# Skip the second down-projection block of an expert by its token count, with a per-expert fill table; move small routing buffers past the mixer

A Trainium2 kernel in raw Bass, reviewed for correctness before it was run.

## The reference

~~~python
import functools
import jax
import jax.numpy as jnp
from jax import lax
import numpy as np
D_MODEL = 1024
BATCH = 1
SEQ = 1024
DEPTH = 1
DEC_BATCH = 8
DEC_SEQ = 8
PAST_LEN = 8192
PAGE_SIZE = 128
N_Q_HEADS = 8
N_KV_HEADS = 2
HEAD_DIM = 64
GQA_GROUP = N_Q_HEADS // N_KV_HEADS
ATT_WIDTH = N_Q_HEADS * HEAD_DIM
KV_WIDTH = N_KV_HEADS * HEAD_DIM
WINDOW = 128
ROPE_THETA = 500000.0
ROT_DIM = HEAD_DIM // 4
POOL_WINDOWS = (2, 4, 8, 16)
POOL_GROUPS = 4
POOL_WIDTH = D_MODEL - ATT_WIDTH
POOL_GROUP_DIM = POOL_WIDTH // POOL_GROUPS
POOL_STATE = 15
MIX_WIDTH = ATT_WIDTH + POOL_WIDTH
IN_WIDTH = ATT_WIDTH + 2 * KV_WIDTH + POOL_WIDTH
N_EXPERTS = 64
TOP_K = 8
N_EXPERT_GROUPS = 8
TOPK_GROUPS = 4
D_EXPERT = 256
D_SHARED = 256
ROUTED_SCALE = 2.5
EXPERT_BLOCK = 128
PLE_DIM = 256
EPS = 1e-6
kernel_name = 'hymba_swa_sink_pool_moe_ple_step'
def rmsnorm(x, g):
    xf = x.astype(jnp.float32)
    y = xf * lax.rsqrt(jnp.mean(xf * xf, axis=-1, keepdims=True) + EPS)
    return (y * g.astype(jnp.float32)).astype(x.dtype)
def swiglu(x, w_gate, w_up, w_down):
    return (jax.nn.silu(x @ w_gate) * (x @ w_up)) @ w_down
def partial_rope(x, pos):
    half = ROT_DIM // 2
    inv = ROPE_THETA ** (-jnp.arange(half, dtype=jnp.float32) * 2.0 / ROT_DIM)
    ang = pos.astype(jnp.float32)[:, None] * inv[None, :]
    cos = jnp.cos(ang)[:, None, :]
    sin = jnp.sin(ang)[:, None, :]
    xr = x[..., :ROT_DIM].astype(jnp.float32)
    x1, x2 = xr[..., :half], xr[..., half:]
    rot = jnp.concatenate([x1 * cos - x2 * sin, x2 * cos + x1 * sin], axis=-1)
    return jnp.concatenate([rot.astype(x.dtype), x[..., ROT_DIM:]], axis=-1)
def sink_attention(q, k, v, mask, sinks):
    s = jnp.einsum('...qhgd,...khd->...hgqk', q.astype(jnp.float32), k.astype(jnp.float32)) * (HEAD_DIM ** -0.5)
    s = jnp.where(mask[..., None, None, :, :], s, -jnp.inf)
    sink = sinks.astype(jnp.float32).reshape(N_KV_HEADS, GQA_GROUP)[:, :, None, None]
    m = jnp.maximum(jnp.max(s, axis=-1, keepdims=True), sink)
    e = jnp.exp(s - m)
    p = e / (jnp.sum(e, axis=-1, keepdims=True) + jnp.exp(sink - m))
    o = jnp.einsum('...hgqk,...khd->...qhgd', p, v.astype(jnp.float32))
    return o.astype(q.dtype)
def attend_prompt(q, k, v, sinks):
    B, S = q.shape[:2]
    nb = S // WINDOW
    qb = q.reshape(B, nb, WINDOW, N_KV_HEADS, GQA_GROUP, HEAD_DIM)
    kb = k.reshape(B, nb, WINDOW, N_KV_HEADS, HEAD_DIM)
    vb = v.reshape(B, nb, WINDOW, N_KV_HEADS, HEAD_DIM)
    kk = jnp.concatenate([jnp.concatenate([jnp.zeros_like(kb[:, :1]), kb[:, :-1]], axis=1), kb], axis=2)
    vv = jnp.concatenate([jnp.concatenate([jnp.zeros_like(vb[:, :1]), vb[:, :-1]], axis=1), vb], axis=2)
    qpos = jnp.arange(S, dtype=jnp.int32).reshape(nb, WINDOW)
    kpos = qpos[:, :1] - WINDOW + jnp.arange(2 * WINDOW, dtype=jnp.int32)[None, :]
    diff = qpos[:, :, None] - kpos[:, None, :]
    mask = (diff >= 0) & (diff <= WINDOW) & (kpos[:, None, :] >= 0)
    o = sink_attention(qb, kk, vv, mask, sinks)
    return o.reshape(B, S, ATT_WIDTH), k[:, -WINDOW:], v[:, -WINDOW:]
def attend_sample(q, k, v, sinks, k_cache, v_cache, q_pos):
    B, S = q.shape[:2]
    C = k_cache.shape[1]
    kk = jnp.concatenate([k_cache.astype(k.dtype), k], axis=1)
    vv = jnp.concatenate([v_cache.astype(v.dtype), v], axis=1)
    kpos = jnp.concatenate([q_pos[0] - C + jnp.arange(C, dtype=jnp.int32), q_pos])
    diff = q_pos[:, None] - kpos[None, :]
    mask = (diff >= 0) & (diff <= WINDOW) & (kpos[None, :] >= 0)
    o = sink_attention(q, kk, vv, mask, sinks)
    return o.reshape(B, S, ATT_WIDTH), kk[:, -C:], vv[:, -C:]
def pool_mix(u_ext, q_pos, w_pool, pool_scale):
    B, n = u_ext.shape[0], q_pos.shape[0]
    f = u_ext.astype(jnp.float32)
    cs = jnp.concatenate([jnp.zeros_like(f[:, :1]), jnp.cumsum(f, axis=1)], axis=1)
    hi = cs[:, POOL_STATE + 1:]
    parts = []
    for g, w in enumerate(POOL_WINDOWS):
        c0, c1 = g * POOL_GROUP_DIM, (g + 1) * POOL_GROUP_DIM
        lo = cs[:, POOL_STATE + 1 - w:POOL_STATE + 1 - w + n, c0:c1]
        count = jnp.minimum(q_pos + 1, w).astype(jnp.float32)[:, None]
        parts.append((hi[..., c0:c1] - lo) / count)
    d = (jnp.concatenate(parts, axis=-1) - f[:, POOL_STATE:]).reshape(B, n, POOL_GROUPS, POOL_GROUP_DIM)
    y = jnp.einsum('bsgc,gcd->bsgd', d, w_pool.astype(jnp.float32)).reshape(B, n, POOL_WIDTH)
    return (y * pool_scale.astype(jnp.float32)).astype(u_ext.dtype)
def routed_experts(xf, idx, wts, w_gate, w_up, w_down):
    T, D = xf.shape
    A = T * TOP_K
    n_blocks = -(-A // EXPERT_BLOCK) + N_EXPERTS
    flat_e = idx.reshape(A).astype(jnp.int32)
    flat_tok = jnp.repeat(jnp.arange(T, dtype=jnp.int32), TOP_K)
    flat_w = wts.reshape(A)
    order = jnp.argsort(flat_e)
    e_sorted = flat_e[order]
    counts = jnp.bincount(flat_e, length=N_EXPERTS).astype(jnp.int32)
    padded = (counts + EXPERT_BLOCK - 1) // EXPERT_BLOCK * EXPERT_BLOCK
    pad_end = jnp.cumsum(padded)
    pad_start = pad_end - padded
    start = jnp.cumsum(counts) - counts
    dest = pad_start[e_sorted] + jnp.arange(A, dtype=jnp.int32) - start[e_sorted]
    slots = n_blocks * EXPERT_BLOCK
    slot_tok = jnp.full((slots,), T, jnp.int32).at[dest].set(flat_tok[order])
    slot_w = jnp.zeros((slots,), xf.dtype).at[dest].set(flat_w[order])
    block_start = jnp.arange(n_blocks, dtype=jnp.int32) * EXPERT_BLOCK
    block_e = jnp.minimum(jnp.searchsorted(pad_end, block_start, side='right'), N_EXPERTS - 1)
    x_pad = jnp.concatenate([xf, jnp.zeros((1, D), xf.dtype)], axis=0)
    def body(acc, blk):
        tok, w, e = blk
        xb = x_pad[tok]
        yb = swiglu(xb, w_gate[e], w_up[e], w_down[e]) * w[:, None]
        return acc.at[tok].add(yb), None
    acc, _ = lax.scan(body, jnp.zeros((T + 1, D), xf.dtype),
                      (slot_tok.reshape(n_blocks, EXPERT_BLOCK), slot_w.reshape(n_blocks, EXPERT_BLOCK), block_e))
    return acc[:T]
def moe_ffn(x, w_router, router_bias, w_exp_gate, w_exp_up, w_exp_down, w_sh_gate, w_sh_up, w_sh_down):
    B, S, D = x.shape
    xf = x.reshape(B * S, D)
    T = xf.shape[0]
    scores = jax.nn.sigmoid(xf.astype(jnp.float32) @ w_router.astype(jnp.float32))
    biased = scores + router_bias.astype(jnp.float32)
    grp_score = jnp.sum(lax.top_k(biased.reshape(T, N_EXPERT_GROUPS, -1), 2)[0], axis=-1)
    _, top_g = lax.top_k(grp_score, TOPK_GROUPS)
    gmask = jnp.any(top_g[..., None] == jnp.arange(N_EXPERT_GROUPS)[None, None, :], axis=1)
    emask = jnp.repeat(gmask, N_EXPERTS // N_EXPERT_GROUPS, axis=1)
    _, idx = lax.top_k(jnp.where(emask, biased, -jnp.inf), TOP_K)
    sel = jnp.take_along_axis(scores, idx, axis=1)
    wts = (sel / jnp.sum(sel, axis=-1, keepdims=True) * ROUTED_SCALE).astype(xf.dtype)
    routed = routed_experts(xf, idx, wts, w_exp_gate, w_exp_up, w_exp_down)
    shared = swiglu(xf, w_sh_gate, w_sh_up, w_sh_down)
    return (routed + shared).reshape(B, S, D)
def decoder_layer(h, p_i, q_pos, attend, pool_prefix, g_mix, w_in, w_pool, pool_scale, g_att_out, g_pool_out,
                  w_out, g_ffn, w_router, router_bias, w_exp_gate, w_exp_up, w_exp_down, w_sh_gate, w_sh_up,
                  w_sh_down, g_ple, w_ple_gate, w_ple_proj):
    B, S, _ = h.shape
    z = rmsnorm(h, g_mix) @ w_in
    q = z[..., :ATT_WIDTH].reshape(B, S, N_Q_HEADS, HEAD_DIM)
    k = z[..., ATT_WIDTH:ATT_WIDTH + KV_WIDTH].reshape(B, S, N_KV_HEADS, HEAD_DIM)
    v = z[..., ATT_WIDTH + KV_WIDTH:ATT_WIDTH + 2 * KV_WIDTH].reshape(B, S, N_KV_HEADS, HEAD_DIM)
    u = z[..., ATT_WIDTH + 2 * KV_WIDTH:]
    q = partial_rope(q, q_pos).reshape(B, S, N_KV_HEADS, GQA_GROUP, HEAD_DIM)
    k = partial_rope(k, q_pos)
    o_att, k_state, v_state = attend(q, k, v)
    u_ext = jnp.concatenate([pool_prefix.astype(u.dtype), u], axis=1)
    o_pool = pool_mix(u_ext, q_pos, w_pool, pool_scale)
    mixed = jnp.concatenate([rmsnorm(o_att, g_att_out), rmsnorm(o_pool, g_pool_out)], axis=-1)
    h = h + mixed @ w_out
    h = h + moe_ffn(rmsnorm(h, g_ffn), w_router, router_bias, w_exp_gate, w_exp_up, w_exp_down,
                    w_sh_gate, w_sh_up, w_sh_down)
    h = h + (p_i.astype(h.dtype) @ w_ple_proj) * jax.nn.sigmoid(rmsnorm(h, g_ple) @ w_ple_gate)
    return h, k_state, v_state, u_ext[:, -POOL_STATE:]
def setup_inputs(seed: int = 0) -> dict:
    key = jax.random.key(seed)
    ks = jax.random.split(key, 32)
    def nrm(k, shape, scale):
        return jax.random.normal(k, shape, jnp.float32) * scale
    win = min(WINDOW, PAST_LEN)
    L = DEPTH
    return {
        'x_prompt': nrm(ks[0], (BATCH, SEQ, D_MODEL), 1.0),
        'x_sample': nrm(ks[1], (DEC_BATCH, DEC_SEQ, D_MODEL), 1.0),
        'cache_k': nrm(ks[2], (L, DEC_BATCH, win, N_KV_HEADS, HEAD_DIM), 1.0),
        'cache_v': nrm(ks[3], (L, DEC_BATCH, win, N_KV_HEADS, HEAD_DIM), 1.0),
        'state_pool': nrm(ks[4], (L, DEC_BATCH, POOL_STATE, POOL_WIDTH), 1.0),
        'p_prompt': nrm(ks[5], (L, BATCH, SEQ, PLE_DIM), 1.0),
        'p_sample': nrm(ks[6], (L, DEC_BATCH, DEC_SEQ, PLE_DIM), 1.0),
        'g_mix': 1.0 + nrm(ks[7], (L, D_MODEL), 0.02),
        'w_in': nrm(ks[8], (L, D_MODEL, IN_WIDTH), D_MODEL ** -0.5),
        'attn_sinks': nrm(ks[9], (L, N_Q_HEADS), 1.0),
        'w_pool': nrm(ks[10], (L, POOL_GROUPS, POOL_GROUP_DIM, POOL_GROUP_DIM), POOL_GROUP_DIM ** -0.5),
        'pool_scale': 1.0 + nrm(ks[11], (L, POOL_WIDTH), 0.1),
        'g_att_out': 1.0 + nrm(ks[12], (L, ATT_WIDTH), 0.02),
        'g_pool_out': 1.0 + nrm(ks[13], (L, POOL_WIDTH), 0.02),
        'w_out': nrm(ks[14], (L, MIX_WIDTH, D_MODEL), MIX_WIDTH ** -0.5),
        'g_ffn': 1.0 + nrm(ks[15], (L, D_MODEL), 0.02),
        'w_router': nrm(ks[16], (L, D_MODEL, N_EXPERTS), D_MODEL ** -0.5),
        'router_bias': nrm(ks[17], (L, N_EXPERTS), 0.01),
        'w_exp_gate': nrm(ks[18], (L, N_EXPERTS, D_MODEL, D_EXPERT), D_MODEL ** -0.5),
        'w_exp_up': nrm(ks[19], (L, N_EXPERTS, D_MODEL, D_EXPERT), D_MODEL ** -0.5),
        'w_exp_down': nrm(ks[20], (L, N_EXPERTS, D_EXPERT, D_MODEL), D_EXPERT ** -0.5),
        'w_sh_gate': nrm(ks[21], (L, D_MODEL, D_SHARED), D_MODEL ** -0.5),
        'w_sh_up': nrm(ks[22], (L, D_MODEL, D_SHARED), D_MODEL ** -0.5),
        'w_sh_down': nrm(ks[23], (L, D_SHARED, D_MODEL), D_SHARED ** -0.5),
        'g_ple': 1.0 + nrm(ks[24], (L, D_MODEL), 0.02),
        'w_ple_gate': nrm(ks[25], (L, D_MODEL, D_MODEL), D_MODEL ** -0.5),
        'w_ple_proj': nrm(ks[26], (L, PLE_DIM, D_MODEL), PLE_DIM ** -0.5),
        'g_final': 1.0 + nrm(ks[27], (D_MODEL,), 0.02),
    }
def reference(x_prompt, x_sample, cache_k, cache_v, state_pool, p_prompt, p_sample, g_mix, w_in, attn_sinks,
              w_pool, pool_scale, g_att_out, g_pool_out, w_out, g_ffn, w_router, router_bias, w_exp_gate,
              w_exp_up, w_exp_down, w_sh_gate, w_sh_up, w_sh_down, g_ple, w_ple_gate, w_ple_proj, g_final):
    hp, hs = x_prompt, x_sample
    kp, vp, pp, ksl, vsl, psl = [], [], [], [], [], []
    pos_p = jnp.arange(x_prompt.shape[1], dtype=jnp.int32)
    pos_s = PAST_LEN + jnp.arange(x_sample.shape[1], dtype=jnp.int32)
    for i in range(DEPTH):
        lw = (g_mix[i], w_in[i], w_pool[i], pool_scale[i], g_att_out[i], g_pool_out[i], w_out[i], g_ffn[i],
              w_router[i], router_bias[i], w_exp_gate[i], w_exp_up[i], w_exp_down[i], w_sh_gate[i], w_sh_up[i],
              w_sh_down[i], g_ple[i], w_ple_gate[i], w_ple_proj[i])
        att_p = functools.partial(attend_prompt, sinks=attn_sinks[i])
        prefix_p = jnp.zeros((hp.shape[0], POOL_STATE, POOL_WIDTH), hp.dtype)
        hp, k1, v1, s1 = decoder_layer(hp, p_prompt[i], pos_p, att_p, prefix_p, *lw)
        att_s = functools.partial(attend_sample, sinks=attn_sinks[i], k_cache=cache_k[i], v_cache=cache_v[i],
                                  q_pos=pos_s)
        hs, k2, v2, s2 = decoder_layer(hs, p_sample[i], pos_s, att_s, state_pool[i], *lw)
        kp.append(k1)
        vp.append(v1)
        pp.append(s1)
        ksl.append(k2)
        vsl.append(v2)
        psl.append(s2)
    y_prompt = rmsnorm(hp, g_final)
    y_sample = rmsnorm(hs, g_final)
    return (y_prompt, y_sample, jnp.stack(kp), jnp.stack(vp), jnp.stack(pp), jnp.stack(ksl), jnp.stack(vsl), jnp.stack(psl))
_drawn_inputs = setup_inputs
def setup_inputs(seed=0):
    import zlib
    import numpy as np
    out = dict(_drawn_inputs(seed))
    spreads = {}
    factors = {'g_ple': 154.406, 'g_final': 30.096}
    for name, (base, spread) in spreads.items():
        noise = np.random.default_rng([zlib.crc32(name.encode()), seed]).standard_normal(out[name].shape)
        drawn = base * np.exp(spread * noise) if base else spread * noise
        out[name] = jnp.asarray(drawn.astype(out[name].dtype))
    for name, factor in factors.items():
        out[name] = (out[name] * factor).astype(out[name].dtype)
    return out
~~~

## The kernel before

This version passed the check below.

Parts that the change does not touch are left out, as marked.

~~~python
from contextlib import ExitStack
import numpy as np
import concourse.bass as bass
from concourse import mybir
F32 = mybir.dt.float32
F32R = mybir.dt.float32r
BF16 = mybir.dt.bfloat16
I32 = mybir.dt.int32
U32 = mybir.dt.uint32
ALU = mybir.AluOpType
ACT = mybir.ActivationFunctionType
AX = mybir.AxisListType
P = 128
D = 1024
SEQ = 1024
PROMPT_TILES = SEQ // P
SEQS = 8
STEPS = 8
NS = SEQS * STEPS
TILES = PROMPT_TILES + 1
SAMPLE = PROMPT_TILES
LAST_PROMPT = PROMPT_TILES - 1
PAST = 8192
HEADS, KV_HEADS, HD = 8, 2, 64
GROUP = HEADS // KV_HEADS
ATT = HEADS * HD
KV = KV_HEADS * HD
POOL = D - ATT
IN_W = ATT + 2 * KV + POOL
K0, V0, U0 = ATT, ATT + KV, ATT + 2 * KV
WINDOW = 128
HALF = HD // 8
THETA = 500000.0
POOL_WINDOWS = (2, 4, 8, 16)
PG = len(POOL_WINDOWS)
PREFIX = 15
KC = D // P
E = 64
EG = 8
TOP = 8
TOP_GROUPS = 4
FE = 256
FC = FE // P
ROUTED_SCALE = 2.5
PLE = 256
EPS = 1e-6
SCALE = HD ** -0.5
NEG = -1e30
CAP = 212
ROUNDS = -(-(SEQ + NS) // CAP)
BLK = (P, CAP - P)
OVER_ROW = E * CAP
SPARE_ROW = OVER_ROW + (SEQ + NS) * TOP
Y_ROWS = SPARE_ROW + CAP
def after(eng, sem, value):
    if not (isinstance(value, int) and value <= 0):
        eng.wait_ge(sem, value)
def pool_after(pool, passed, sem, value):
    after(pool, sem, value)
    pool.sem_inc(passed, 1)
class Chain:
    def __init__(self, eng, sem):
        self.eng, self.sem, self.n = eng, sem, 0
    def did(self, ins):
        ins.then_inc(self.sem, 1)
        self.n += 1
    def wait(self):
        self.eng.wait_ge(self.sem, self.n)
    def clear(self):
        self.wait()
        self.eng.sem_clear(self.sem)
        self.n = 0
def rstd(own, pool, dst, src, width, half, ready):
    own.did(pool.tensor_scalar(dst, src, 1.0 / width, EPS, ALU.mult, ALU.add))
    own.wait()
    pool.tensor_tensor(dst, dst, half, ALU.pow).then_inc(ready, 1)
def build(nc, a, o, c):
    rows_dram = nc.dram_tensor("rows_dram", (TILES * P, D), F32, kind="Internal").ap()
    y_dram = nc.dram_tensor("y_dram", (Y_ROWS, D), F32, kind="Internal").ap()
    o_dram = nc.dram_tensor("o_dram", (4, P, HD), F32, kind="Internal").ap()
    with ExitStack() as ctx:
        def sb(name, shape, dt=F32):
            return ctx.enter_context(nc.sbuf_tensor(name, shape, dt))
        keep = dict(
            resid=sb("resid", [P, TILES, D]),
            ident=sb("ident", [P, P]),
            w_big=sb("w_big", [P, KC * IN_W]),
            raw_g=sb("raw_g", [P, KC, FE]), raw_u=sb("raw_u", [P, KC, FE]), raw_d=sb("raw_d", [P, FC, D]),
            place=sb("place", [P, E + 3, TILES]),
            w8=sb("w8", [P, TILES, TOP]),
            slots=sb("slots", [P, TILES * TOP], I32),
            rounds=sb("rounds", [1, 1], I32),
            y_row=sb("y_row", [1, ROUNDS * E], I32),
            **{n: ctx.enter_context(nc.semaphore(n)) for n in ("g_ld", "u_ld", "d_ld", "router_ld", "output_ld", "passed")},
        )
        mixer(nc, a, o, c, keep, o_dram)
        with ExitStack() as split:
            for m in "gud":
                for part in ("hi", "lo"):
                    name = f"{part}_{m}"
                    keep[name] = split.enter_context(nc.sbuf_tensor(name, keep[f"raw_{m}"].shape, F32R))
                    keep[f"{part}_set_{m}"] = ctx.enter_context(nc.semaphore(f"{part}_set_{m}"))
            router(nc, a, c, keep, rows_dram, y_dram)
            experts(nc, a, c, keep, rows_dram, y_dram)
        output(nc, a, o, keep, y_dram)
def router_weights(a, c, keep):
    parts = (("s_gate", KC * FE, a["w_sh_gate"][0].rearrange("(p k) f -> p k f", k=KC), dict(k=KC)),
             ("s_up", KC * FE, a["w_sh_up"][0].rearrange("(p k) f -> p k f", k=KC), dict(k=KC)),
             ("s_down", FC * D, a["w_sh_down"][0].rearrange("(f p) d -> p f d", p=P), dict(k=FC)),
             ("g_ffn", D, a["g_ffn"][0:1, :].broadcast_to([P, D]), None),
             ("w_r", KC * E, a["w_router"][0].rearrange("(p k) e -> p k e", k=KC), dict(k=KC)),
             ("bias", E, a["router_bias"][0:1, :].broadcast_to([P, E]), None),
             ("iota_e", E, c["iota_e"], None), ("tri_f", P, c["tri"], None), ("valid", TILES, c["valid"], None))
    at, views = 0, {}
    for name, n, src, split in parts:
        place = keep["w_big"][:, at:at + n]
        views[name] = (place.rearrange("p (k f) -> p k f", **split) if split else place, src)
        at += n
    return views
HI_PARTS = dict(g=1, u=2, d=1)
def split_hi(act, keep, name, m, part):
    raw, hi = keep[f"raw_{name}"], keep[f"hi_{name}"]
    n = raw.shape[1] // HI_PARTS[name]
    w = slice(part * n, (part + 1) * n)
    act.activation(hi[:, w, :], raw[:, w, :], ACT.Copy).then_inc(keep[f"hi_set_{name}"], 1)
def split_lo(dve, keep, name, m):
    raw, hi, lo = keep[f"raw_{name}"], keep[f"hi_{name}"], keep[f"lo_{name}"]
    dve.wait_ge(keep[f"hi_set_{name}"], HI_PARTS[name] * (m + 1))
    dve.tensor_tensor(lo[:], raw[:], hi[:].bitcast(F32), ALU.subtract).then_inc(keep[f"lo_set_{name}"], 1)
def mixer(nc, a, o, c, keep, o_dram):
    resid, ident = keep["resid"], keep["ident"]
    with ExitStack() as ctx:
        def sb(name, shape, dt=F32):
            return ctx.enter_context(nc.sbuf_tensor(name, shape, dt))
        def sem(name):
            return ctx.enter_context(nc.semaphore(name))
# ... lines 137 to 147 left out
        amask = sb("amask", [P, 2, 2 * P])
        smask = sb("smask", [P, 2, P + NS])
        pmat = sb("pmat", [P, 3, PG, P])
        row = sb("row", [P, D])
# ... lines 152 to 176 left out
        kcT = probT[:].rearrange("p h b q -> p (h b q)")[:, SEQS * KV:2 * SEQS * KV].rearrange(
            "p (b k) -> p b k", b=SEQS)
        prob_s = prob[:].rearrange("p h k -> p (h k)")[:, 0:4 * (P + NS)].rearrange("p (c k) -> p c k", c=4)
        ptc = prob[:].rearrange("p h k -> p (h k)")[:, 1024:1024 + 4 * P].rearrange("p (c k) -> p c k", c=4)
        ptn = prob[:].rearrange("p h k -> p (h k)")[:, 1536:1536 + 4 * P].rearrange("p (c k) -> p c k", c=4)
        X = [ctx.enter_context(nc.psum_tensor(f"X{i}", [P, 512], F32)) for i in range(2)]
        Z = [ctx.enter_context(nc.psum_tensor(f"Z{i}", [P, 512], F32)) for i in range(2)]
        S = [ctx.enter_context(nc.psum_tensor(f"S{i}", [P, 512], F32)) for i in range(4)]
# ... lines 185 to 187 left out
        ident_set, zeroed, sumsq, xs_ready, x_tr, x_ev, z_done, zq_ev, zk_ev = (sem(n) for n in (
            "ident_set", "zeroed", "sumsq", "xs_ready", "x_tr", "x_ev", "z_done", "zq_ev", "zk_ev"))
        roped, d_done, dT_ev, qk_tr, qk_ev, s_done, y_done, m_ready, p_ready = (sem(n) for n in (
            "roped", "d_done", "dT_ev", "qk_tr", "qk_ev", "s_done", "y_done", "m_ready", "p_ready"))
        pt_tr, pt_dve, pt_act, o_done, prev_copied, mix_raw, mix_sq, mixed, m_tr, m_ev = (
            sem(n) for n in ("pt_tr", "pt_dve", "pt_act", "o_done", "prev_copied", "mix_raw", "mix_sq", "mixed",
# ... lines 194 to 198 left out
        NCONST = 8
        Z_IN = ((S[1], 0, 512), (S[2], 512, 1024), (S[3], 1024, IN_W))
        block = ctx.enter_context(nc.Block())
        @block.sync
        def _(sp):
# ... lines 204 to 215 left out
            sp.dma_start(resid[:, 1:PROMPT_TILES, :],
                         a["x_prompt"][0, P:SEQ, :].rearrange("(t p) d -> p t d", p=P)).then_inc(x_ld, 16)
            sp.dma_start(resid[0:NS, SAMPLE, :], a["x_sample"].rearrange("b s d -> (b s) d")).then_inc(x_ld, 16)
            sp.dma_start(g_mid[:, 0:ATT], a["g_att_out"][0:1, :].broadcast_to([P, ATT])).then_inc(c_ld, 16)
            sp.dma_start(g_mid[:, ATT:D], a["g_pool_out"][0:1, :].broadcast_to([P, POOL])).then_inc(c_ld, 16)
# ... lines 221 to 230 left out
            sp.dma_start(keep["raw_g"][:], a["w_exp_gate"][0, 0].rearrange("(p k) f -> p k f", k=KC)).then_inc(
                keep["g_ld"], 16)
            sp.dma_start(keep["raw_u"][:], a["w_exp_up"][0, 0].rearrange("(p k) f -> p k f", k=KC)).then_inc(
                keep["u_ld"], 16)
            sp.wait_ge(roped, PROMPT_TILES)
            sp.wait_ge(zk_ev, 2 * PROMPT_TILES)
# ... lines 237 to 242 left out
            for dst, src in router_weights(a, c, keep).values():
                sp.dma_start(dst, src).then_inc(keep["router_ld"], 16)
            sp.wait_ge(roped, TILES)
            sp.wait_ge(zk_ev, 2 * TILES)
# ... lines 247 to 252 left out
            sp.wait_ge(os_ready, 1)
            sp.dma_start(o_dram.rearrange("c p d -> p c d"), o_s).then_inc(o_st, 16)
            sp.wait_ge(o_st, 16)
            sp.wait_ge(o_done, TILES)
            by_seq = o_dram.rearrange("(h g) (i j s) d -> h i g s j d", g=KV_HEADS, i=4, s=STEPS)
            for b in range(SEQS):
                for g in range(KV_HEADS):
# ... lines 260 to 265 left out
        def _(pool):
            pool.memset(resid[NS:P, SAMPLE, :], 0.0).then_inc(zeroed, 1)
            pool.wait_ge(zeroed, 1)
            pool.memset(ident[:], 0.0).then_inc(ident_set, 1)
# ... lines 270 to 278 left out
            def norm_x(t, n):
                pool_after(pool, keep["passed"], sumsq, t + 1)
                rstd(own, pool, st[0:n, 1:2], st[0:n, 0:1], D, half[0:n, 0:1], x_rstd)
            def norm_mix(t, n):
                pool_after(pool, keep["passed"], mix_sq, 2 * t + 2)
                rstd(own, pool, st[0:n, 4:6], st[0:n, 2:4], ATT, half[0:n, :], m_rstd)
            def keep_previous(t):
# ... lines 286 to 301 left out
        def _(pe):
# ... lines 303 to 340 left out
            def pool_map(t, n):
                pe.wait_ge(dT_ev, t + 1)
                for g in range(PG):
                    ins = pe.matmul(X[0][0:n, g * P:(g + 1) * P], dT[:, g, 0:n] if n == P else
                                    dT[:].rearrange("p g q -> p (g q)")[:, g * n:(g + 1) * n],
                                    w_pool[:, g, :], start=True, stop=True)
                ins.then_inc(y_done, 1)
            def project_out(t, n, half):
                pe.wait_ge(m_ev, 2 * t + 2)
# ... lines 350 to 534 left out
        def _(dve):
# ... lines 536 to 581 left out
            def pool_scale(t, n):
                dve.wait_ge(y_done, t + 1)
                dve.tensor_tensor(mix[0:n, ATT:D], X[0][0:n, :], p_scale[0:n, :], ALU.mult).then_inc(mix_raw, 1)
            def mix_norm(t, n):
# ... lines 586 to 683 left out
def router(nc, a, c, keep, rows_dram, y_dram):
    resid, ident, place, w8, slots, rounds, y_row = (
        keep[n] for n in ("resid", "ident", "place", "w8", "slots", "rounds", "y_row"))
    LAST = TILES - 1
    with ExitStack() as ctx:
        def sb(name, shape, dt=F32):
            return ctx.enter_context(nc.sbuf_tensor(name, shape, dt))
        def sem(name):
            return ctx.enter_context(nc.semaphore(name))
# ... lines 693 to 731 left out
        X = [ctx.enter_context(nc.psum_tensor(f"RX{i}", [P, 512], F32)) for i in range(2)]
        R, G, U, C = (ctx.enter_context(nc.psum_tensor(n, [P, 512], F32)) for n in ("RR", "RG", "RU", "RC"))
        Y = [ctx.enter_context(nc.psum_tensor(f"RY{i}", [P, 512], F32)) for i in range(2)]
# ... lines 735 to 743 left out
        def _(sp):
            sp.dma_start(keep["raw_d"][:], a["w_exp_down"][0, 0].rearrange("(f p) d -> p f d", p=P)).then_inc(
                keep["d_ld"], 16)
            with sp.Fori(0, TILES) as t:
                at = sp.snap(t * P)
                sp.wait_ge(row_ready, t + 1)
                sp.dma_start(rows_dram[bass.ds(at, P)], row[:]).then_inc(row_st, 16)
            sp.wait_ge(row_st, 16 * TILES)
            sp.wait_ge(rounds_known, 1)
            n_rounds = sp.value_load(rounds[0:1, 0:1], min_val=1, max_val=ROUNDS)
            with sp.If(n_rounds > 1):
                whole = (Y_ROWS - OVER_ROW) // P
                with sp.Fori(0, whole) as i:
                    at = sp.snap(i * P + OVER_ROW)
                    sp.dma_start(y_dram[bass.ds(at, P)], zero[:]).then_inc(cleared, 16)
                rest = Y_ROWS - OVER_ROW - whole * P
                sp.dma_start(y_dram[Y_ROWS - rest:Y_ROWS], zero[0:rest, :]).then_inc(cleared, 16)
# ... lines 761 to 779 left out
        def _(pe):
# ... lines 781 to 788 left out
            def tile(t, following):
# ... lines 790 to 808 left out
                for half in range(2):
                    for f in range(FC):
                        ins = pe.matmul(Y[half][:], hid[:, f, :], s_down[:, f, half * 512:(half + 1) * 512],
                                        start=(f == 0), stop=(f == FC - 1))
                    ins.then_inc(y_done, 1)
            transposes(0)
            pe.wait_ge(keep["router_ld"], 16 * 9)
            pe.wait_ge(consts, 5)
            tile(0, lambda: transposes(1))
            with pe.Fori(1, LAST) as t:
                tile(t, lambda: transposes(t + 1))
            tile(LAST, lambda: None)
# ... lines 821 to 825 left out
        def _(act):
# ... lines 827 to 852 left out
            tile(0, lambda: following(0, True))
            with act.Fori(1, LAST - 1) as t:
                tile(t, lambda: following(t, True))
            tile(LAST - 1, lambda: following(LAST - 1, False))
            tile(LAST, lambda: None)
        @block.vector
        def _(dve):
# ... lines 860 to 874 left out
            def choose(t):
# ... lines 876 to 917 left out
                own.wait()
                own.did(dve.tensor_scalar(maskf[:], maskf[:], valid[:, bass.ds(t, 1)], None, ALU.mult))
                own.wait()
                dve.tensor_copy(maskb[:], maskf[:]).then_inc(mask_ready, 1)
# ... lines 922 to 934 left out
                own.did(dve.tensor_copy(place[:, 0:E, t], pe_pos[:]))
                own.did(dve.tensor_tensor(sofar[:], sofar[:], maskf[:], ALU.add))
                hot_sum(pe_pos[:], pos8[:, t, :])
                own.wait()
                dve.tensor_copy(sums[:, 0:1], sums[:, 1:2]).then_inc(placed, 1)
            def shared(t):
                dve.wait_ge(e_ready, 2 * t + 2)
                own.did(dve.tensor_tensor(sg[:, 1, :], sg[:, 0, :], G[:, 0:FC * P], ALU.mult))
                own.wait()
                dve.wait_ge(u_done, t + 1)
                dve.tensor_tensor(hid[:].rearrange("p f q -> p (f q)"), sg[:, 1, :], U[:, 0:FC * P],
                                  ALU.mult).then_inc(h_ready, 1)
            def tile(t, then):
                choose(t)
                shared(t)
                weights(t)
                places(t)
                for half in range(2):
                    dve.wait_ge(y_done, 2 * t + half + 1)
                    w = slice(half * 512, (half + 1) * 512)
                    dve.tensor_tensor(resid[:, t, w], Y[half][:], resid[:, t, w], ALU.add).then_inc(y_added, 1)
                then()
                own.clear()
            dve.wait_ge(keep["router_ld"], 16 * 9)
            norm(0)
            for name in "gu":
                split_lo(dve, keep, name, 0)
            dve.wait_ge(consts, 5)
            own.did(dve.tensor_copy(tri[:], tri_f))
            own.wait()
            norm(1)
            tile(0, lambda: norm(2))
            with dve.Fori(1, LAST - 1) as t:
                tile(t, lambda: norm(t + 2))
            tile(LAST - 1, lambda: None)
            tile(LAST, lambda: None)
            count, more, upto, first, flag, base = (cnt[:, i, :] for i in range(6))
            dve.wait_ge(count_done, TILES + 1)
            own.did(dve.tensor_copy(count, C[0:1, 0:E]))
            own.did(dve.memset(one_f[:], 1.0))
            own.wait()
            own.did(dve.tensor_reduce(top[:, 0:1], count, AX.X, ALU.max))
            own.did(dve.tensor_scalar(more, count, CAP + 0.5, None, ALU.is_gt))
            own.did(dve.memset(top[:, 1:2], 1.0))
            own.wait()
            own.did(dve.tensor_scalar(tmp[0:1, 0, 0:1], top[:, 0:1], CAP + 0.5, None, ALU.is_gt))
            for r in range(2, ROUNDS):
                own.wait()
                own.did(dve.tensor_tensor(top[:, 1:2], top[:, 1:2], tmp[0:1, 0, 0:1], ALU.add))
                own.did(dve.tensor_scalar(flag, count, r * CAP + 0.5, None, ALU.is_gt))
                own.wait()
                own.did(dve.tensor_scalar(tmp[0:1, 0, 0:1], top[:, 0:1], r * CAP + 0.5, None, ALU.is_gt))
                own.did(dve.tensor_tensor(more, more, flag, ALU.add))
            own.wait()
            own.did(dve.tensor_tensor(top[:, 1:2], top[:, 1:2], tmp[0:1, 0, 0:1], ALU.add))
            own.did(dve.tensor_tensor_scan(upto, one_f[:, 0:E], more, 0.0, ALU.mult, ALU.add))
            own.wait()
            dve.tensor_copy(rounds[:], top[:, 1:2]).then_inc(rounds_known, 1)
            own.did(dve.tensor_tensor(first, upto, more, ALU.subtract))
            own.wait()
            own.did(dve.tensor_scalar(first, first, float(CAP), float(OVER_ROW - SPARE_ROW), ALU.mult, ALU.add))
            own.did(dve.tensor_scalar(y_row[:, 0:E], iota_e[0:1, :], float(CAP), None, ALU.mult))
            own.wait()
            for r in range(1, ROUNDS):
                own.did(dve.tensor_scalar(flag, more, r - 0.5, None, ALU.is_gt))
                own.did(dve.tensor_scalar(base, first, float((r - 1) * CAP), None, ALU.add))
                own.wait()
                own.did(dve.tensor_tensor(base, base, flag, ALU.mult))
                own.wait()
                own.did(dve.tensor_scalar(y_row[:, r * E:(r + 1) * E], base, float(SPARE_ROW), None, ALU.add))
                own.wait()
            own.did(dve.scalar_tensor_tensor(out=base, in0=iota_e[0:1, :], scalar=-float(CAP), in1=first,
                                             op0=ALU.mult, op1=ALU.add))
            own.wait()
            dve.tensor_scalar(base, base, float(SPARE_ROW - CAP), None, ALU.add).then_inc(shift_ready, 1)
            dve.wait_ge(count_done, TILES + 2)
            own.did(dve.tensor_copy(shift[:], C[:, 0:E]))
            row_of = tmp[:, 0, :]
            own.did(dve.scalar_tensor_tensor(out=row_of, in0=idx8[:].rearrange("p t k -> p (t k)"), scalar=float(CAP),
                                             in1=pos8[:].rearrange("p t k -> p (t k)"), op0=ALU.mult, op1=ALU.add))
            own.wait()
            own.did(dve.tensor_scalar(row_of, row_of, -1.0, None, ALU.add))
            own.clear()
            dve.wait_ge(rounds_known, 1)
            n_rounds = dve.value_load(rounds[0:1, 0:1], min_val=1, max_val=ROUNDS)
            with dve.If(n_rounds > 1):
                for t in range(TILES):
                    own.did(dve.tensor_tensor(
# ... lines 1023 to 1039 left out
def experts(nc, a, c, keep, rows_dram, y_dram):
    ident, place, rounds, y_row = (keep[n] for n in ("ident", "place", "rounds", "y_row"))
    raw = dict(g=keep["raw_g"], u=keep["raw_u"], d=keep["raw_d"])
    ld = dict(g=keep["g_ld"], u=keep["u_ld"], d=keep["d_ld"])
    with ExitStack() as ctx:
        def sb(name, shape, dt=F32):
            return ctx.enter_context(nc.sbuf_tensor(name, shape, dt))
        def sem(name):
            return ctx.enter_context(nc.semaphore(name))
# ... lines 1049 to 1063 left out
        tok = sb("tok", [P, TILES, 2], BF16)
        idx = sb("idx", [P, 2], I32)
        idx_f = sb("idx_f", [P, 2])
        warm = sb("warm", [1, 2])
        GU = [ctx.enter_context(nc.psum_tensor(f"GU{i}", [P, 512], F32)) for i in range(2)]
        T = [ctx.enter_context(nc.psum_tensor(f"T{i}", [P, 512], F32)) for i in range(4)]
        Y = [ctx.enter_context(nc.psum_tensor(f"Y{i}", [P, 512], F32)) for i in range(2)]
        L = T[3][:, 2 * CAP:2 * CAP + 4]
        lo_set = {m: keep[f"lo_set_{m}"] for m in "gud"}
        consts, hot_ready, l_done, idx_ready, rows_ld, x_tr, x_hi_ev, x_lo_ev = (
            sem(n) for n in ("consts3", "hot_ready", "l_done", "idx_ready", "rows_ld", "x_tr3", "x_hi_ev", "x_lo_ev"))
        g_used, gu_done, sig_ready, h_ready, y_done, y_ev, y_st = (
            sem(n) for n in ("g_used", "gu_done", "sig_ready", "h_ready3", "y_done3", "y_ev", "y_st"))
        act_passed, warmed = sem("act_passed"), sem("warmed")
        dve_own, pool_on = sem("dve_own_experts"), sem("pool_on")
        NJ = E + 1
        NL = E + 2
        NH = E + 3
        block = ctx.enter_context(nc.Block())
        def each_round(eng, body):
            n = eng.value_load(rounds[0:1, 0:1], min_val=1, max_val=ROUNDS)
            with eng.Fori(0, n) as r:
                body(r)
        @block.sync
        def _(sp):
            def load(e, m):
                for name, w in (("g", "w_exp_gate"), ("u", "w_exp_up"), ("d", "w_exp_down")):
                    src = a[w][0][bass.ds(e, 1)]
                    src = (src.rearrange("e (f p) d -> p (e f) d", p=P) if name == "d" else
                           src.rearrange("e (p k) f -> p (e k) f", k=KC))
# ... lines 1094 to 1097 left out
            def one_round(r):
                with sp.Fori(0, E - 1) as n:
                    e = sp.snap(n + 1)
                    load(e, r * E + n)
                load(0, r * E + (E - 1))
            each_round(sp, one_round)
            sp.dma_start(output_weights(keep)[0],
                         a["w_ple_gate"][0].rearrange("(p k) n -> p k n", k=KC)).then_inc(keep["output_ld"], 16)
            sp.dma_start(output_weights(keep)[1],
                         a["w_ple_proj"][0].rearrange("(f p) d -> p f d", p=P)).then_inc(keep["output_ld"], 16)
        @block.gpsimd
        def _(pool):
            pool.memset(hot[:, :, CAP:2 * P], 0.0).then_inc(pool_on, 1)
            pool.memset(warm[:], 0.0).then_inc(pool_on, 1)
            def one_round(r):
                with pool.Fori(0, NL) as k:
                    pool_after(pool, keep["passed"], idx_ready, r * NL + k + 2)
                    pool_after(pool, keep["passed"], x_tr, 4 * (r * NJ + k) + 1)
                    for b in range(2):
                        pool.indirect_dma_start(
                            out=rows[0:BLK[b], b, :], out_offset=None, in_=rows_dram[:, :],
                            in_offset=bass.IndirectOffsetOnAxis(ap=idx[0:BLK[b], b:b + 1], axis=0),
                        ).then_inc(rows_ld, 16)
                pool_after(pool, keep["passed"], rows_ld, 32 * NL * r + 32 * NL)
            each_round(pool, one_round)
        @block.tensor
        def _(pe):
            def three(out, lhs, rhs, first, last):
                for i, (x, w) in enumerate(((0, 0), (0, 1), (1, 0))):
                    ins = pe.matmul(out, lhs[x], rhs[w], start=first and i == 0, stop=last and i == 2)
                return ins
            def make_list(j, h, rows_read):
                pe.wait_ge(hot_ready, h + 1)
                pe.wait_ge(idx_ready, j + 1)
                pe.wait_ge(x_lo_ev, rows_read)
                for b in range(2):
                    for t in range(TILES):
                        ins = pe.matmul(L[:, 2 * b:2 * b + 2], hot[:, t, b * P:(b + 1) * P], tok[:, t, :],
                                        start=(t == 0), stop=(t == TILES - 1))
                ins.then_inc(l_done, 1)
            def transposes(j, gathered):
                pe.wait_ge(rows_ld, 32 * gathered)
                for i in range(4):
                    bank = T[i]
                    if i == 0:
                        pe.wait_ge(x_lo_ev, 4 * j + 1)
                    for k in range(2):
                        for b in range(2):
                            ins = pe.transpose(bank[:, k * CAP + b * P:k * CAP + b * P + BLK[b]],
                                               rows[0:BLK[b], b, (2 * i + k) * P:(2 * i + k + 1) * P],
                                               ident[0:BLK[b], 0:BLK[b]])
                    ins.then_inc(x_tr, 1)
            def gate_up(m):
                for mat, off in (("g", 0), ("u", CAP)):
                    pe.wait_ge(lo_set[mat], m + 1)
                    for f in range(FC):
                        for k in range(KC):
                            w = slice(f * P, (f + 1) * P)
                            ins = three(GU[f][:, off:off + CAP], (hi[mat][:, k, w], lo[mat][:, k, w]),
                                        (x_hi[:, k, :], x_lo[:, k, :]), k == 0, k == KC - 1)
                        if mat == "u":
                            ins.then_inc(gu_done, 1)
                    if mat == "g":
                        ins.then_inc(g_used, 1)
            def down(m):
                pe.wait_ge(lo_set["d"], m + 1)
                for q in range(4):
                    b, half = divmod(q, 2)
                    rows_b = slice(b * P, b * P + BLK[b])
                    cols = slice(half * 512, (half + 1) * 512)
                    pe.wait_ge(y_ev, 4 * m + q + 1)
                    for f in range(FC):
                        if q == 0:
                            pe.wait_ge(h_ready, 2 * m + f + 1)
                        ins = three(Y[half][0:BLK[b], :], (h_hi[:, f, rows_b], h_lo[:, f, rows_b]),
                                    (hi["d"][:, f, cols], lo["d"][:, f, cols]), f == 0, f == FC - 1)
                    ins.then_inc(y_done, 1)
            pe.wait_ge(consts, 16)
            pe.wait_ge(pool_on, 1)
            def one_round(r):
                make_list(r * NL, r * NH, 4 * r * NJ + 1)
                transposes(r * NJ, r * NL + 1)
                make_list(r * NL + 1, r * NH + 1, 4 * r * NJ + 5)
                with pe.Fori(0, E) as n:
                    pe.wait_ge(x_lo_ev, 4 * (r * NJ + n) + 5)
                    gate_up(r * E + n)
                    make_list(r * NL + n + 2, r * NH + n + 2, 4 * (r * NJ + n) + 5)
                    transposes(r * NJ + n + 1, r * NL + n + 2)
                    down(r * E + n)
            each_round(pe, one_round)
        @block.scalar
        def _(act):
            def x_parts(j):
                for i in range(4):
                    act.wait_ge(x_tr, 4 * j + i + 2)
                    act.activation(x_hi[:, 2 * i:2 * i + 2, :], T[i][:, 0:2 * CAP].rearrange(
                        "p (k q) -> p k q", k=2), ACT.Copy).then_inc(x_hi_ev, 1)
            act.sem_inc(x_tr, 1)
            act.sem_inc(y_ev, 1)
            act.wait_ge(pool_on, 2)
            act.wait_ge(ld["d"], 16)
            split_hi(act, keep, "d", 0, 0)
            def copy_out(m, q):
                b, half = divmod(q, 2)
                act.wait_ge(y_done, 4 * m + q + 1)
                act.activation(y[0:BLK[b], b, half * 512:(half + 1) * 512], Y[half][0:BLK[b], :],
                               ACT.Copy).then_inc(y_ev, 1)
            def store(first, m, b):
                at = act.snap(first + b * P)
                act.wait_ge(y_ev, 4 * m + 2 * b + 4)
                act.dma_start(y_dram[bass.ds(at, BLK[b])], y[0:BLK[b], b, :]).then_inc(y_st, 16)
            def one_round(r):
                x_parts(r * NJ)
                with act.Fori(0, E) as n:
                    m = r * E + n
                    j = r * NJ + n + 1
                    first = act.value_load(y_row[0:1, bass.ds(m, 1)], min_val=0, max_val=SPARE_ROW)
                    act.activation(warm[:], warm[:], ACT.Sigmoid).then_inc(warmed, 1)
                    act.wait_ge(ld["g"], 16 * m + 32)
# ... lines 1217 to 1234 left out
                act.wait_ge(y_st, 32 * E * r + 32 * E + 16)
                act.sem_inc(act_passed, 1)
            each_round(act, one_round)
        @block.vector
        def _(dve):
            own = Chain(dve, dve_own)
            def one_hot(j, e):
                dve.wait_ge(l_done, j + 1)
                dve.tensor_tensor(hot[:, :, 0:CAP],
                                  iota1[:].rearrange("p (a s) -> p a s", a=1).broadcast_to([P, TILES, CAP]),
                                  place[:, e, :].rearrange("p (t a) -> p t a", a=1).broadcast_to([P, TILES, CAP])
                                  if isinstance(e, int) else
                                  place[:, bass.ds(e, 1), :].rearrange("p a t -> p t a").broadcast_to(
                                      [P, TILES, CAP]),
                                  ALU.is_equal).then_inc(hot_ready, 1)
# ... lines 1250 to 1260 left out
            def hidden(m, f):
# ... lines 1262 to 1268 left out
                dve.tensor_tensor(h_lo[:, f, :], h2[:, f, :], h_hi[:, f, :].bitcast(F32),
                                  ALU.subtract).then_inc(h_ready, 1)
            dve.sem_inc(l_done, 1)
            dve.sem_inc(idx_ready, 1)
            dve.sem_inc(x_lo_ev, 1)
            dve.sem_inc(y_ev, 1)
            dve.wait_ge(consts, 16)
            dve.wait_ge(y_st, 16)
# ... lines 1277 to 1280 left out
            def one_round(r):
# ... lines 1282 to 1287 left out
                own.clear()
                with dve.Fori(0, E) as n:
                    m = r * E + n
                    following = dve.snap(n + 3)
# ... lines 1292 to 1308 left out
def output(nc, a, o, keep, y_dram):
    resid, ident, w8, slots = (keep[n] for n in ("resid", "ident", "w8", "slots"))
    LAST = TILES - 1
    with ExitStack() as ctx:
        def sb(name, shape, dt=F32):
            return ctx.enter_context(nc.sbuf_tensor(name, shape, dt))
        def sem(name):
            return ctx.enter_context(nc.semaphore(name))
# ... lines 1317 to 1320 left out
        yk = sb("yk", [P, TOP, D])
        idx = sb("idx_k", [P, TOP], I32)
        wk = sb("wk", [P, TOP])
        ple_t = sb("ple_t", [P, PLE])
# ... lines 1325 to 1333 left out
        X = [ctx.enter_context(nc.psum_tensor(f"OX{i}", [P, 512], F32)) for i in range(2)]
        XP = ctx.enter_context(nc.psum_tensor("OXP", [P, 512], F32))
        J = [ctx.enter_context(nc.psum_tensor(f"OJ{i}", [P, 512], F32)) for i in range(2)]
        G = [ctx.enter_context(nc.psum_tensor(f"OG{i}", [P, 512], F32)) for i in range(2)]
# ... lines 1338 to 1345 left out
        pool_own, rstd_ready, fin_ready = sem("pool_own_output"), sem("rstd_ready4"), sem("fin_ready")
        block = ctx.enter_context(nc.Block())
        @block.sync
        def _(sp):
            sp.dma_start(g_ple[:], a["g_ple"][0:1, :].broadcast_to([P, D])).then_inc(w_ld, 16)
            sp.dma_start(ple[:, 0:PROMPT_TILES, :], a["p_prompt"][0, 0].rearrange("(t p) d -> p t d", p=P)).then_inc(
                w_ld, 16)
            sp.dma_start(ple[0:NS, SAMPLE, :], a["p_sample"][0].rearrange("b s d -> (b s) d")).then_inc(w_ld, 16)
            sp.dma_start(g_fin[:], a["g_final"].rearrange("(a d) -> a d", a=1).broadcast_to([P, D])).then_inc(w_ld, 16)
            with sp.Fori(0, PROMPT_TILES) as t:
                at = sp.snap(t * P)
                sp.wait_ge(out_ready, t + 1)
                sp.dma_start(o["y_prompt"][0][bass.ds(at, P)], out[:]).then_inc(out_st, 16)
            sp.wait_ge(out_ready, TILES)
            sp.dma_start(o["y_sample"].rearrange("b s d -> (b s) d"), out[0:NS, :]).then_inc(out_st, 16)
            sp.wait_ge(out_st, 16 * TILES)
        @block.gpsimd
        def _(pool):
            pool.memset(ple[NS:P, SAMPLE, :], 0.0).then_inc(zeroed, 1)
            pool.wait_ge(zeroed, 1)
            pool.memset(half[:], -0.5).then_inc(zeroed, 1)
            n_rounds = pool.value_load(keep["rounds"][0:1, 0:1], min_val=1, max_val=ROUNDS)
            def gathers(t):
                pool_after(pool, keep["passed"], added, TOP * t)
                pool.tensor_copy(idx[:], slots[:, bass.ds(t * TOP, TOP)]).then_inc(idx_ready, 1)
                pool.tensor_copy(wk[:], w8[:, t, :]).then_inc(wk_ready, 1)
                pool_after(pool, keep["passed"], idx_ready, t + 1)
                for several, table in ((n_rounds < 2, y_dram[0:OVER_ROW, :]), (n_rounds > 1, y_dram[:, :])):
                    with pool.If(several):
                        for k in range(TOP):
                            pool.indirect_dma_start(
                                out=yk[:, k, :], out_offset=None, in_=table,
                                in_offset=bass.IndirectOffsetOnAxis(ap=idx[:, k:k + 1], axis=0)).then_inc(y_ld[k], 16)
            def ple_inputs(t):
                if isinstance(t, int) and t == 0:
# ... lines 1381 to 1408 left out
        def _(pe):
# ... lines 1410 to 1443 left out
            transposes(0)
            pe.wait_ge(keep["output_ld"], 16 * 2)
            tile(0)
            with pe.Fori(1, LAST) as t:
# ... lines 1448 to 1582 left out
OUTS = {
# ... lines 1584 to 1589 left out
def kernel(**inputs):
# ... lines 1591 to 1594 left out
    def declare(prefix, named):
        aps = {}
        for name, x in named.items():
            x = np.ascontiguousarray(x)
            arrays[f"{prefix}_{name}"] = x
            aps[name] = nc.dram_tensor(f"{prefix}_{name}", x.shape, mybir.dt.from_np(x.dtype),
# ... lines 1601 to 1604 left out
    o = {name: nc.dram_tensor(f"out_{name}", shape, F32, kind="ExternalOutput").ap() for name, shape in OUTS.items()}
# ... lines 1606 to 1609 left out
~~~

## The change

The router already counts the tokens of each expert, so the count is kept as an int32 table `fill`, with later rounds set to `CAP`. In the expert loop the tensor engine loads the entry for its expert and runs the down projection of slots 128 to 211 only when more than 128 slots are filled. Otherwise it credits `y_done` with the two missing steps, so the copy and store pipeline keeps its fixed count. The small routing buffers are now allocated after the mixer, which leaves the mixer's SBUF free of them and makes room for the table.

~~~diff
--- before.py
+++ after.py
@@ -86,15 +86,18 @@
             ident=sb("ident", [P, P]),
             w_big=sb("w_big", [P, KC * IN_W]),
             raw_g=sb("raw_g", [P, KC, FE]), raw_u=sb("raw_u", [P, KC, FE]), raw_d=sb("raw_d", [P, FC, D]),
             place=sb("place", [P, E + 3, TILES]),
+            **{n: ctx.enter_context(nc.semaphore(n)) for n in ("g_ld", "u_ld", "d_ld", "router_ld", "output_ld", "passed")},
+        )
+        mixer(nc, a, o, c, keep, o_dram)
+        keep |= dict(
             w8=sb("w8", [P, TILES, TOP]),
             slots=sb("slots", [P, TILES * TOP], I32),
             rounds=sb("rounds", [1, 1], I32),
             y_row=sb("y_row", [1, ROUNDS * E], I32),
-            **{n: ctx.enter_context(nc.semaphore(n)) for n in ("g_ld", "u_ld", "d_ld", "router_ld", "output_ld", "passed")},
+            fill=sb("fill", [1, ROUNDS * E], I32),
         )
-        mixer(nc, a, o, c, keep, o_dram)
         with ExitStack() as split:
             for m in "gud":
                 for part in ("hi", "lo"):
                     name = f"{part}_{m}"
@@ -970,10 +973,12 @@
             tile(LAST, lambda: None)
             count, more, upto, first, flag, base = (cnt[:, i, :] for i in range(6))
             dve.wait_ge(count_done, TILES + 1)
             own.did(dve.tensor_copy(count, C[0:1, 0:E]))
+            own.did(dve.memset(keep["fill"][:, E:ROUNDS * E], CAP))
             own.did(dve.memset(one_f[:], 1.0))
             own.wait()
+            own.did(dve.tensor_copy(keep["fill"][:, 0:E], count))
             own.did(dve.tensor_reduce(top[:, 0:1], count, AX.X, ALU.max))
             own.did(dve.tensor_scalar(more, count, CAP + 0.5, None, ALU.is_gt))
             own.did(dve.memset(top[:, 1:2], 1.0))
             own.wait()
@@ -1159,11 +1164,18 @@
                             ins.then_inc(gu_done, 1)
                     if mat == "g":
                         ins.then_inc(g_used, 1)
             def down(m):
+                filled = pe.value_load(keep["fill"][0:1, bass.ds(m, 1)], min_val=0, max_val=SEQ + NS)
                 pe.wait_ge(lo_set["d"], m + 1)
-                for q in range(4):
-                    b, half = divmod(q, 2)
+                down_block(m, 0)
+                with pe.If(filled > P):
+                    down_block(m, 1)
+                with pe.If(filled < P + 1):
+                    pe.sem_inc(y_done, 2)
+            def down_block(m, b):
+                for half in range(2):
+                    q = 2 * b + half
                     rows_b = slice(b * P, b * P + BLK[b])
                     cols = slice(half * 512, (half + 1) * 512)
                     pe.wait_ge(y_ev, 4 * m + q + 1)
                     for f in range(FC):
~~~

## The check

The check is the build for the chip, then a run in the instruction-level simulator with its race detector on. The run must end, and the outputs must be finite and agree with the reference within bounds. The ways it can end:

A. it passes
B. a data race: two accesses to the same memory (SBUF, PSUM or DRAM) that nothing orders, a PSUM bank conflict among them
C. a semaphore race: a wait that different increments can meet, or an increment or clear that is not ordered with a wait and can change what the wait sees
D. deadlock or hang: instructions wait on each other for ever, whether the build finds the cycle, the simulator stops, or the run times out
E. NaN or inf turns up in an output or on the way
F. wrong values: finite, but they differ from the reference by more than the check allows
G. a read of memory that was never written or still holds another tile's data, or an access out of bounds
H. the build refuses the kernel: no space, an operand or instruction that the hardware rules do not allow, or a check of the builder such as low-precision accumulation
I. the chip stops the program with an error

## The review, before the run

**Allocation.** `w8`, `slots`, `rounds`, `y_row` and `fill` are created after `mixer(...)` returns. The visible mixer code uses none of them. `router`, `experts` and `output` fetch them from `keep` later. They now lie on former mixer memory, as the router's own tensors and the hi/lo halves already did, under the same block boundary. `fill` costs 6 * 64 * 4 = 1536 bytes per partition. A rough sum for the expert phase is about 200 KB, under the roughly 208 KiB usable.

**`fill` contents.** `count` is copied from PSUM and `own.wait()` follows. Only then does `tensor_copy(keep["fill"][:, 0:E], count)` read it. The memset covers entries `E` to `ROUNDS * E`, so every entry is written. The PE reads it in the next block, as ACT reads `y_row`, which is also written only under `own.did`. The bound `max_val=SEQ + NS` holds.

**Threshold.** Rows are `idx * CAP + pos - 1`, so 128 tokens fill slots 0 to 127 and block 1 is needed only for `filled > P`. `filled < P + 1` is the exact complement. The mean load is 1088 * 8 / 64 = 136, so both branches should be taken.

**Skipped data.** ACT still copies q=2 and q=3 from `Y[half][0:84]`. These hold block 0 of the same expert, which is written and finite. They land in slots that no token of that expert addresses. No NaN or wrong gather follows.

**Totals.** `y_done` rises by 4 per expert on either path, so no wait starves. `y_ev` starts at 2 and still gains one per copy. The next expert's q=0 waits for `4m+5`, so the copy of q=2 has left bank 0; q=1 waits for all four copies. Reuse of the down weights, if keyed on `y_done` at `4m+4`, stays safe because that total needs both matmul increments.

**Order of the increments.** This deserves the least trust. Block 0 signals through `ins.then_inc(y_done, 1)` on its last matmul for each half, which fires on completion. The replacement is `pe.sem_inc(y_done, 2)`, attached to no matmul. Nothing between the two waits for the matmuls. `value_load` comes before block 0, the two `If` tests only read a register, and q=1's `pe.wait_ge(y_ev, 4 * m + q + 1)` is met by copies of the previous expert.

The Trainium skill's PSUM page says that an increment on a sequencer-only instruction follows dispatch of earlier matmuls, not their completion. It calls that sequence unsafe as a completion signal.

Suppose `y_done` is `4m` and the matmuls of q=0 and q=1 are in flight. The free-standing increment can make it `4m+2`. ACT's `act.wait_ge(y_done, 4 * m + q + 1)` then passes for q=0 at `4m+1` and for q=1 at `4m+2`, with neither bank finished. ACT would read `Y[0]` or `Y[1]` while the PE writes it. Even if the run happens to complete in order, each of those waits can be met by a matmul's increment or by the `sem_inc`, with no ordering between them.

The old code had only completion increments here. The other `sem_inc` calls on these pipeline semaphores are start-up credits given before the loop. The kernel's `Chain`, which waits on a semaphore between dependent instructions of one engine, suggests that the detector does not take program order for completion. A semaphore complaint on `y_done` is therefore the likeliest first failure, with the PSUM data race behind it. It passes only if the simulator retires `sem_inc` after the earlier matmuls.

Chances: A 27%, B 13%, C 49%, D 2%, E 1%, F 2%, G 1%, H 4%, I 1%.

Forecast: C

## The result

The version failed with a semaphore race.

~~~text
SemaphoreRace: Activation (I-2945) waits for semaphore $201 y_done3 >= 5, which can be met by PE (I-2789) (incremented it to 5) and also by PE (I-2823) (incremented it to 8): on hardware the wait may pass after either.
~~~

## The repair

A later version passed the same check. Against the failing version:

~~~diff
--- before.py
+++ after.py
@@ -1165,18 +1165,19 @@
                     if mat == "g":
                         ins.then_inc(g_used, 1)
             def down(m):
                 filled = pe.value_load(keep["fill"][0:1, bass.ds(m, 1)], min_val=0, max_val=SEQ + NS)
                 pe.wait_ge(lo_set["d"], m + 1)
                 down_block(m, 0)
                 with pe.If(filled > P):
                     down_block(m, 1)
                 with pe.If(filled < P + 1):
+                    pe.wait_ge(y_done, 4 * m + 2)
                     pe.sem_inc(y_done, 2)
             def down_block(m, b):
                 for half in range(2):
                     q = 2 * b + half
                     rows_b = slice(b * P, b * P + BLK[b])
                     cols = slice(half * 512, (half + 1) * 512)
                     pe.wait_ge(y_ev, 4 * m + q + 1)
                     for f in range(FC):
                         if q == 0:
~~~

## Why

**The lines at fault.** On the skipped path the change raises `y_done` with an increment that belongs to no matmul:

`with pe.If(filled < P + 1):`
`    pe.sem_inc(y_done, 2)`

Block 0 of the same expert has just issued two groups of matmuls. Each group signals with `ins.then_inc(y_done, 1)`, which fires when its last matmul completes. Between those matmuls and the `sem_inc` the PE waits for nothing that depends on them. `value_load` stands before block 0. The two `If` tests only use its result. The last wait issued, `pe.wait_ge(y_ev, 4 * m + q + 1)` for q=1, needs `4m+2`. That is the two start-up credits plus four copies for each earlier expert, so no copy of the present expert is involved.

**The arithmetic of the message.** ACT waits in `copy_out` with `act.wait_ge(y_done, 4 * m + q + 1)`, and q runs from 0 to 3. A wait for 5 is therefore m=1, q=0, since both paths add 4 per expert and expert 0 leaves `y_done` at 4. The rightful increment is that of the last matmul of q=0, from 4 to 5, which matches I-2789. The q=1 matmul makes 6, and the `sem_inc` of 2 makes 8, which matches I-2823.

In the simulated run the values came in that order. Nothing enforced it. From 4, the `sem_inc` alone would give 6, which already meets `>= 5` while neither matmul group has finished. Hence the detector says that the wait "may pass after either".

The other reading is that I-2823 is the q=3 matmul, going from 7 to 8. That fits badly. The earlier version had four matmul increments per expert and passed, and the repair touches only the skipped branch.

**The repair.** One line does it: `pe.wait_ge(y_done, 4 * m + 2)` before the `sem_inc`. Only the matmul completions of q=0 and q=1 can bring the count from `4m` to `4m+2`, because the increment of 2 now comes after the wait. So `4m+1` and `4m+2` each have one source again. The `sem_inc` supplies `4m+3` and `4m+4` together.

This is a cure and does not merely silence the check. The PE now really holds the credit back until both banks are complete, and ACT cannot enter `Y[0]` or `Y[1]` early. The price is that the PE waits for its own matmuls to finish for each skipped expert.

**What is not involved.** The move of `w8`, `slots`, `rounds` and `y_row` behind `mixer`, the `fill` table with its memset and copy, the threshold `filled > P`, and the stale `Y` rows copied for q=2 and q=3 are all the same in the version that passed.

**Not settled.** The message does not say why expert 1 is named and not expert 0. If expert 0 had more than 128 tokens and took the full path, that would explain it, but no count is shown. Whether the data race on `Y` would also have been reported is not run.

## On a chip

Yes, it could do harm. The Trainium skill's PSUM page says that semaphore operations run on the sequencer, which waits for earlier instructions to be dispatched and not completed, so the free-standing increment can fire with the block 0 matmuls in flight. ACT could then read a `Y` bank the PE is still writing, which by that page raises `PSUM_COLLISION` and mostly returns wrong data; no chip run is shown.

## The review in hindsight

The forecast was right, and so was the cause. The deciding step was to ask what stands between the block 0 matmuls and the credit: "Nothing between the two waits for the matmuls." The review then put numbers on it, from `4m` to `4m+2` by the `sem_inc` alone. With m=1 that is the hazard on the reported wait: 4 would become 6 and meet a wait for 5.

One sentence names a condition for a pass that turned out not to suffice: "It passes only if the simulator retires `sem_inc` after the earlier matmuls." In the failing run the increment raised the count to 8. As a step of 2 it found 6 already there, so both matmul increments had landed first. The check failed all the same, because it judges whether the order is enforced and not whether it happened. The review had just given the reason: "Even if the run happens to complete in order, each of those waits can be met by a matmul's increment or by the `sem_inc`". That sentence was a reason to put less than 27% on A.

The "PSUM data race behind it" is a sound inference from the code, but no message shown reports it.

## What to carry to other kernels

When work is made conditional and the skipped path repays its semaphore steps, find out whether the repaid steps can overtake completions still in flight on the same semaphore. A free-standing increment does not stand for completion of earlier matmuls, so check that an explicit drain stands before it, or a wait on a count that cannot be reached before those matmuls have completed. Matching totals say nothing about which increment meets a given wait. A simulated run in which the values arrive in the right order can still fail, because the race check asks what enforces that order.
